# A change to a kernel

A Trainium2 kernel in raw Bass. Each change is traced through the code before it is run; then its result is given, and at the end why.

## The inputs

From the reference program:

~~~python
D_MODEL = 1024
BATCH = 1
SEQ = 128
DEPTH = 2
DEC_BATCH = 1
DEC_SEQ = 128
PAST_LEN = 128
GRID_W = 64
HD = 64
A_HEADS = 8
A_KV_HEADS = 2
A_GROUP = A_HEADS // A_KV_HEADS
WINDOW = 128
BLK = 128
B_HEADS = 4
B_HD = 64
C_HEADS = 8
C_NOPE = 64
C_ROPE = 32
C_V = 64
Q_LORA = 256
KV_LORA = 128
BRANCH_A = A_HEADS * HD
BRANCH_B = B_HEADS * 2 * B_HD
BRANCH_C = C_HEADS * C_V
IN_SPLITS = (A_HEADS * HD, A_KV_HEADS * HD, A_KV_HEADS * HD,
             B_HEADS * 2 * B_HD, B_HEADS * 2 * B_HD, B_HEADS * 2 * B_HD,
             Q_LORA, KV_LORA, C_ROPE, 3 * D_MODEL)
IN_COLS = sum(IN_SPLITS)
N_EXPERTS = 64
TOP_K = 6
N_GROUPS = 8
TOPK_GROUPS = 4
F_EXPERT = 256
F_SHARED = 256
ROUTED_SCALE = 2.5
QBLK = 128
ROPE_BASE = 10000.0
EPS = 1e-6
NEG = -1e30
kernel_name = "hybrid_diffusion_prefix_trunk_step"
~~~

The reference program's inputs, by name, type and shape:

~~~text
x_prompt: float32 [1, 128, 1024]
x_sample: float32 [1, 128, 1024]
cache_swa_k: float32 [1, 2, 128, 2, 64]
cache_swa_v: float32 [1, 2, 128, 2, 64]
cache_dif_k: float32 [1, 2, 128, 4, 2, 64]
cache_dif_v: float32 [1, 2, 128, 4, 128]
cache_mla_ckv: float32 [1, 2, 128, 128]
cache_mla_kpe: float32 [1, 2, 128, 32]
c: float32 [1, 1024]
c_ctx: float32 [1024]
w_mod: float32 [2, 1024, 6144]
b_mod: float32 [2, 6144]
norm_attn_pre: float32 [2, 1024]
norm_attn_post: float32 [2, 1024]
norm_ffn_pre: float32 [2, 1024]
norm_ffn_post: float32 [2, 1024]
w_in: float32 [2, 1024, 5792]
swa_sink: float32 [2, 8]
dif_lq1: float32 [2, 64]
dif_lk1: float32 [2, 64]
dif_lq2: float32 [2, 64]
dif_lk2: float32 [2, 64]
dif_subln: float32 [2, 128]
mla_q_norm: float32 [2, 256]
mla_w_uq: float32 [2, 256, 768]
mla_kv_norm: float32 [2, 128]
mla_w_ukv: float32 [2, 128, 1024]
w_branch_a: float32 [2, 512, 1024]
w_branch_b: float32 [2, 512, 1024]
w_branch_c: float32 [2, 512, 1024]
w_out: float32 [2, 1024, 1024]
router_w: float32 [2, 1024, 64]
router_bias: float32 [2, 64]
moe_w_gate: float32 [2, 64, 1024, 256]
moe_w_up: float32 [2, 64, 1024, 256]
moe_w_down: float32 [2, 64, 256, 1024]
shared_w_gate: float32 [2, 1024, 256]
shared_w_up: float32 [2, 1024, 256]
shared_w_down: float32 [2, 256, 1024]
~~~

## The kernel

This version passes the check below. Parts that the changes do not touch are left out, as marked.

~~~python
import math
from contextlib import ExitStack
import numpy as np
import concourse.bass as bass
from concourse import mybir
from concourse.bass import ds
F32 = mybir.dt.float32
I32 = mybir.dt.int32
U32 = mybir.dt.uint32
ALU = mybir.AluOpType
ACT = mybir.ActivationFunctionType
X = mybir.AxisListType.X
P = 128
D = 1024
KC = D // P
T = 256
# ... lines 17 to 19 left out
EPS = 1e-6
A_HEADS, A_KV, HD = 8, 2, 64
B_HEADS = 4
C_HEADS, C_NOPE, C_ROPE, C_V = 8, 64, 32, 64
C_QK = C_NOPE + C_ROPE
Q_LORA, KV_LORA = 256, 128
N_EXPERTS, N_GROUPS, TOP_K, TOPK_GROUPS, F_EXPERT = 64, 8, 6, 4, 256
# ... lines 27 to 41 left out
MOD_BATCH = 4
L_MOD = (0, 4, 10, 16, 22, 28)
L_QA, L_KVA, L_QD, L_KD, L_VD, L_QC = (8, 9), 14, (15, 20), (21, 26), (27, 32), 33
# ... lines 45 to 55 stand in the diff
def projections_out(job):
    return job + 1 + (job >= 2) + (job >= Z_KVC)
def rope_tables(dim, rows, first):
# ... lines 59 to 62 left out
    cos, sin, swap = np.ones((P, P), np.float32), np.zeros((P, P), np.float32), np.zeros((P, P), np.float32)
# ... lines 64 to 82 left out
def hybrid_layers(nc, a, o):
    with ExitStack() as ctx:
        def sb(name, shape, dt=F32):
            return ctx.enter_context(nc.sbuf_tensor(name, shape, dt))
        def sem(name):
            return ctx.enter_context(nc.semaphore(name))
        PS = ctx.enter_context(nc.psum_tensor("PS", [P, 8, 512], F32))
# ... lines 90 to 95 left out
        ident, ones = cst["ident"], cst["ones"]
# ... lines 97 to 101 left out
        post1 = sb("post1", [P, KC, 2])
        pre2 = sb("pre2", [P, KC, 2])
        post2 = sb("post2", [P, KC, 2])
        sink = sb("sink", [P, A_HEADS])
        nsink = sb("nsink", [P, A_HEADS])
        rbias = sb("rbias", [P, N_EXPERTS])
        lamc = sb("lamc", [P, 2])
        lame = sb("lame", [P, 4])
        subl = sb("subl", [P, 1])
        condE = sb("condE", [P, KC, 2])
        negm = sb("negm", [P, 2, 4])
        psums = sb("psums", [P, 2, 4])
        sinke = sb("sinke", [P, 2, 4])
        prec = sb("prec", [P, 2, 4])
# ... lines 116 to 123 stand in the diff
            if len(dims) == 2:
                return v.rearrange("p (a b) -> p a b", a=dims[0])
            if len(dims) == 3:
                return v.rearrange("p (a b c) -> p a b c", a=dims[0], b=dims[1])
            return v
        gates = view(0, 24, T)
        sq_x = view(0, KC, T)
# ... lines 131 to 139 left out
        qA = view(8192, 4, T)
        qB = view(9216, 4, T)
        qC = view(10240, C_HEADS, T)
        kA = view(12288, 384)
        kB = view(12672, B_HEADS, 384)
# ... lines 145 to 151 left out
        probT = view(21760, 2, 512)
        rope_t = view(20736, 512)
        lam_in = view(21248, 4, HD)
        lam_t = view(21504, 2, HD)
# ... lines 156 to 162 stand in the diff
        aT = view(17280, KC, T)
        sq_a = view(6144, KC, T)
# ... lines 165 to 179 left out
        h2T = view(17408, KC, T)
# ... lines 181 to 188 left out
        def norm_scratch(at, n):
            return [region[:, at + i * n:at + (i + 1) * n] for i in range(3)]
        ring_in = [sem(f"ring_in{i}") for i in range(RING_SLOTS)]
        ring_free = sem("ring_free")
        start_in, consts_in = sem("start_in"), sem("consts_in")
        params_in, weights_in, caches_in, lam_loaded, rw_in = (
            sem("params_in"), sem("weights_in"), sem("caches_in"), sem("lam_loaded"), sem("rw_in"))
        x_ready = sem("x_ready")
        start_tr, cond_exp, cond_ready = sem("start_tr"), sem("cond_exp"), sem("cond_ready")
        params_free, params_tr = sem("params_free"), sem("params_tr")
        mod_done, mod_staged, mod_tr, mod_read, mod_ready = (
            sem("mod_done"), sem("mod_staged"), sem("mod_tr"), sem("mod_read"), sem("mod_ready"))
        sq_ready, ssq_ready, ssq_read, lora_ready = (
# ... lines 202 to 215 stand in the diff
        htok_tr, htok_ready = sem("htok_tr"), sem("htok_ready")
        shared_gu, shared_tanh, shared_hid = sem("shared_gu"), sem("shared_tanh"), sem("shared_hid")
        sel_ready, keys_tr, npass_ready = sem("sel_ready"), sem("keys_tr"), sem("npass_ready")
        xg_set, gw_ready, table_in = sem("xg_set"), sem("gw_ready"), sem("table_in")
        list_ready, list_tr, rows_ready = sem("list_ready"), sem("list_tr"), sem("rows_ready")
        xg_in = [sem(f"xg_in{i}") for i in range(XG)]
        xe_tr, xe_ready, gu_done, tanh_ready, hid_ready, hid_tr, hidT_ready, down_done, og_ready, hot_ready, comb_done = (
            sem("xe_tr"), sem("xe_ready"), sem("gu_done"), sem("tanh_ready"), sem("hid_ready"), sem("hid_tr"),
            sem("hidT_ready"), sem("down_done"), sem("og_ready"), sem("hot_ready"), sem("comb_done"))
        vector_step = sem("vector_step")
        pass_step, expert_step, tail_step, start_step = (
            sem("pass_step"), sem("expert_step"), sem("tail_step"), sem("start_step"))
        state_out, taken = sem("state_out"), sem("taken")
        end_tr, end_ev, y_out = sem("end_tr"), sem("end_ev"), sem("y_out")
# ... lines 230 to 242 left out
        def _(sp):
            passes = sp.alloc_register("sp_passes")
            sp.reg_mov(passes, 0)
            with sp.Fori(0, DEPTH) as l:
                rounds = sp.snap(l * ROUNDS + sp.snap(passes, min_val=0, max_val=8) * PASS_ROUNDS)
                def load(n, dst, src, base=rounds):
                    sp.wait_ge(ring_free, (base + n // RING_SLOTS) * RING_SLOTS + n % RING_SLOTS + 1)
                    sp.dma_start(dst, src).then_inc(ring_in[n % RING_SLOTS], 16)
# ... lines 251 to 364 left out
        def _(pe):
            stage = view(0, 2, D)
            crow = view(2048, D)
            def transpose(out, in_, n=P):
                return pe.transpose(out, in_, ident[0:n, 0:n])
# ... lines 370 to 382 left out
            with pe.Fori(0, DEPTH) as l:
                before_l = pe.snap(passes, min_val=0, max_val=8)
                rounds = pe.snap(l * ROUNDS + before_l * PASS_ROUNDS)
                def arrived(n, base=None):
                    count = (rounds if base is None else base) + (n // RING_SLOTS + 1)
                    pe.wait_ge(ring_in[n % RING_SLOTS], count * 16)
                def sum_squares(n, src, chunks, out, frees=0):
                    before_n = sum(SQ_PARTS[:n])
                    for c in range(chunks):
                        if SQ_PARTS[n] == 4 and c % 2 == 0:
                            pe.wait_ge(sq_ready, l * sum(SQ_PARTS) + (before_n + c // 2 + 1))
                        elif SQ_PARTS[n] == 1 and c == 0:
                            pe.wait_ge(sq_ready, l * sum(SQ_PARTS) + (before_n + 1))
                        last = pe.matmul(out, ones, src[:, c, :], start=(c == 0), stop=(c == chunks - 1))
                        if c == 0 and frees:
                            release(last, frees)
                    return last
# ... lines 400 to 424 left out
                sum_squares(0, sq_x, KC, PS[:, 0, 0:T], frees=1).then_inc(ssq_ready, 1)
# ... lines 426 to 435 left out
                    transpose(PS[:, 3, P:2 * P], st_ckv)
                    transpose(PS[0:C_QK, 3, 2 * P:3 * P], st_kpe).then_inc(prep_done, 1)
# ... lines 438 to 454 stand in the diff
                    w = slot_cols(L_QA[j], 256)
                    for m in range(2):
# ... lines 457 to 463 left out
                    last.then_inc(z_done, 1)
                mod_batch(2, frees=1)
                arrived(L_KVA)
                bank_emptied(2)
# ... lines 468 to 474 left out
                last.then_inc(z_done, 1)
# ... lines 476 to 484 left out
                def project_rows(j, n):
# ... lines 486 to 494 left out
                    last.then_inc(z_done, 1)
# ... lines 496 to 499 left out
                project(Z_QC, L_QC)
                pe.wait_ge(weights_in, (l + 1) * 2 * 16)
                bank_emptied(Z_KVC)
# ... lines 503 to 505 left out
                        release(last)
                for k in range(KC):
# ... lines 508 to 515 stand in the diff
                    if i >= 5:
                        pe.wait_ge(prep_ev, l * PREP_JOBS + i - 4)
                    return 2 + i % 5
                gate_job(0)
                pe.wait_ge(mod_read, l * 3 + 3)
                projected(6)
                for i, src in ((2, qA[:, :, P:T]), (3, qB[:, :, P:T]), (4, kB[:, :, P:T])):
                    b = prep_bank(i)
                    pe.matmul(PS[:, b, :], cst["swap_ab"], src, start=True, stop=True).then_inc(prep_done, 1)
                projected(Z_KVC)
# ... lines 526 to 532 left out
                sum_squares(1, sq_lora, 2, PS[:, 7, 0:T]).then_inc(ssq_ready, 1)
                gate_job(1)
                pe.wait_ge(ssq_read, l * NORMS + 2)
                pe.wait_ge(sq_ready, l * sum(SQ_PARTS) + sum(SQ_PARTS[:3]))
                pe.matmul(PS[:, 7, 0:T], ones, sq_lora[:, 2, :], start=True, stop=True).then_inc(ssq_ready, 1)
# ... lines 538 to 568 left out
                def scores(u):
                    br, t, g = ATT[u]
                    b = 2 + 2 * (u % 2)
                    q0, k0, kn = t * P, t * P, P + t * P
                    if u < 2:
                        pe.wait_ge(prep_ev, l * PREP_JOBS + PREP_JOBS)
                    else:
                        pe.wait_ge(prob_exp, (l * UNITS + u - 1) * 4)
                    n = 4 if t == 0 else 2
                    for i in range(n):
                        if br == "A":
                            h = n * g + i
                            kv, c = h // 4, h % 4
                            last = pe.matmul(PS[:, b, i * kn:(i + 1) * kn], qA[HD * kv:HD * (kv + 1), c, q0:q0 + P],
                                             kA[HD * kv:HD * (kv + 1), k0:k0 + kn], start=True, stop=True)
                        elif br == "B":
                            j, m = divmod(i, 2)
                            h = (n // 2) * g + j
                            last = pe.matmul(PS[:, b + m, j * kn:(j + 1) * kn], qB[HD * m:HD * (m + 1), h, q0:q0 + P],
                                             kB[HD * m:HD * (m + 1), h, k0:k0 + kn], start=True, stop=True)
                        else:
                            h = n * g + i
                            last = pe.matmul(PS[:, b, i * kn:(i + 1) * kn], qC[0:C_QK, h, q0:q0 + P],
                                             kC[0:C_QK, h, k0:k0 + kn], start=True, stop=True)
                    last.then_inc(scores_done, 1)
                def transposes(u):
                    br = ATT[u][0]
                    pe.wait_ge(prob_ready, l * UNITS + u + 1)
                    if u >= 1:
                        pe.wait_ge(probT_ready, l * UNITS + u)
                    for i in range(2 if br == "B" else 4):
                        last = transpose(PS[:, 6, i * P:(i + 1) * P], prob[:, u % 2, i * P:(i + 1) * P])
                    last.then_inc(prob_tr, 1)
                def weighted_values(u):
                    br, t, g = ATT[u]
                    pe.wait_ge(probT_ready, l * UNITS + u + 1)
                    if u >= 1:
                        pe.wait_ge(o_ready, l * UNITS + u)
                    heads = (2 if t == 0 else 1) if br == "B" else (4 if t == 0 else 2)
                    for kt in range(t + 1):
                        for i in range(heads):
                            h = heads * g + i
                            tile = kt + t
                            if br == "A":
                                v = vA[:, tile, (h // 4) * HD:(h // 4 + 1) * HD]
                            elif br == "B":
                                v = vB[:, tile, h * P:(h + 1) * P]
                            else:
                                v = vC[:, tile, h * C_V:(h + 1) * C_V]
                            if br == "B":
                                out = PS[:, 7, i * P:(i + 1) * P]
# ... lines 620 to 644 stand in the diff
                    if n == 0 and j >= 2:
# ... lines 646 to 655 stand in the diff
                                         start=(k == 0), stop=(k == 3))
                        if n == 0 and k == 0 and jj == 0:
# ... lines 658 to 663 stand in the diff
                    for m in range(2):
                        for k in range(KC):
                            if j == 0 and m == 0:
                                pe.wait_ge(merged_ready, l * KC + k + 1)
                            last = pe.matmul(PS[:, 4 + j, m * T:(m + 1) * T], w[:, k, m * P:(m + 1) * P], merged[:, k, :],
                                             start=(k == 0), stop=(k == KC - 1))
# ... lines 670 to 677 stand in the diff
                    for k in range(KC):
                        last = pe.matmul(PS[:, 0, t * N_EXPERTS:(t + 1) * N_EXPERTS], h2T[:, k, t * P:(t + 1) * P], rw[:, k, :],
# ... lines 680 to 683 left out
                for j in range(4):
                    t, half = divmod(j, 2)
                    for c in range(4):
                        last = transpose(PS[:, 4 + j, c * P:(c + 1) * P], h2T[:, 4 * half + c, t * P:(t + 1) * P])
                    last.then_inc(htok_tr, 1)
                for n in range(2):
                    arrived(L_SH + n)
# ... lines 691 to 716 left out
                with pe.Fori(0, npass) as p:
                    q = pe.snap(before_l + p)
                    base = pe.snap(rounds + ROUNDS + p * PASS_ROUNDS)
                    done = pe.snap(q * N_EXPERTS)
# ... lines 721 to 749 left out
                    def transpose_inputs(e, frees=0):
                        pe.wait_ge(xg_in[e % XG], q * (16 * N_EXPERTS // XG) + 16 * (e // XG + 1))
                        if e >= 1:
                            pe.wait_ge(xe_ready, done + e)
# ... lines 754 to 758 left out
                    def combine(e, frees=0):
                        pe.wait_ge(og_ready, done + (e + 1))
                        pe.wait_ge(hot_ready, done + (e + 1))
# ... lines 762 to 778 left out
                    pe.wait_ge(xe_ready, done + 1)
                    gate_up(0, 0)
                    gate_up(0, 1)
                    for e in range(N_EXPERTS):
                        if e + 1 < N_EXPERTS:
                            pe.wait_ge(xe_ready, done + (e + 2))
# ... lines 785 to 790 left out
                            transpose_inputs(e + 2, frees=1)
                        if e >= 1:
# ... lines 793 to 799 stand in the diff
                for c in range(4):
                    last = transpose(PS[:, j, c * P:(c + 1) * P], xT[:, 4 * half + c, t * P:(t + 1) * P])
                last.then_inc(end_tr, 1)
        @block.scalar
        def _(act):
            def bank(b):
                return PS[:, b, :]
            def halves(b):
                return b.rearrange("p (m t) -> p m t", m=2)
            act.wait_ge(start_tr, 5)
            act.activation(condE[:], PS[:, 4, 0:2 * KC].rearrange("p (t k) -> p k t", t=2), ACT.Exp, scale=-1.0).then_inc(cond_exp, 1)
            passes = act.alloc_register("act_passes")
            act.reg_mov(passes, 0)
            with act.Fori(0, DEPTH) as l:
                before_l = act.snap(passes, min_val=0, max_val=8)
                def squares(dst, src):
                    act.activation(dst, src, ACT.Square).then_inc(sq_ready, 1)
# ... lines 817 to 820 left out
                def modulate(call, dst, scale, shift):
                    act.wait_ge(mod_ready, l * 2 + call + 1)
                    for c in range(KC):
                        act.wait_ge(hn_ready, l * 2 * KC + call * KC + c + 1)
                        for t in range(2):
                            act.activation(dst[:, c, t * P:(t + 1) * P], dst[:, c, t * P:(t + 1) * P], ACT.Identity,
                                           scale=scale[:, c, t:t + 1], bias=shift[:, c, t:t + 1]).then_inc(h_ready, 1)
                def projected(j):
                    act.wait_ge(z_done, l * Z_JOBS + j + 1)
                    return bank(j % 2)
                squares_in_parts(sq_x, xT, lambda part: act.wait_ge(x_ready, l * XR + 4 * (part + 1)))
                act.wait_ge(x_ready, (l + 1) * XR)
                def stage_mod(group):
                    act.wait_ge(mod_done, l * 3 + group + 1)
                    act.activation(mod_rows[:, group, :], bank((1, 5, 6)[group]), ACT.Copy).then_inc(mod_staged, 1)
                stage_mod(0)
                modulate(0, hT, pre1, modT[:, 0:KC, :])
                for j in range(2):
                    act.activation(qA[:, 2 * j:2 * j + 2, :], halves(projected(j)), ACT.Copy).then_inc(z_ev, 1)
                b = projected(2)
                act.activation(kA[:, 0:T], b[:, 0:T], ACT.Copy).then_inc(z_ev, 1)
                act.activation(vA[:, 0:2, :], halves(b[:, T:2 * T]), ACT.Copy).then_inc(z_ev, 1)
                for j in (3, 4):
                    if j == 4:
                        stage_mod(1)
                    act.activation(qB[:, 2 * j - 6:2 * j - 4, :], halves(projected(j)), ACT.Copy).then_inc(z_ev, 1)
                for j in (5, 6):
                    act.activation(kB[:, 2 * j - 10:2 * j - 8, 0:T], halves(projected(j)), ACT.Copy).then_inc(z_ev, 1)
                for j in (7, 8):
                    if j == 8:
                        stage_mod(2)
                    act.activation(vB[:, 0:2, (j - 7) * T:(j - 6) * T], halves(projected(j)), ACT.Copy).then_inc(z_ev, 1)
                act.activation(qcT, halves(projected(Z_QC)), ACT.Copy).then_inc(z_ev, 1)
                b = projected(Z_KVC)
                act.activation(kvcT, b[:, 0:T], ACT.Copy).then_inc(z_ev, 1)
                act.activation(kC[0:C_QK, 0, 0:T], b[0:C_QK, T:2 * T], ACT.Copy).then_inc(z_ev, 1)
                act.wait_ge(z_ev, l * projections_out(Z_JOBS - 1) + projections_out(Z_KVC))
                act.wait_ge(mod_tr, l * 3 + 3)
                squares(sq_lora[:, 0:2, :], qcT)
# ... lines 860 to 869 stand in the diff
                    b = 2 + 2 * (u % 2)
                    n, kn = (4, P) if t == 0 else (2, 2 * P)
                    if u >= 2:
                        act.wait_ge(prob_tr, l * UNITS + u - 1)
                    if br == "A":
                        act.activation(sinke[:, u % 2, 0:n], sinke[:, u % 2, 0:n], ACT.Exp).then_inc(sink_exp, 1)
                    for i in range(n):
                        m, j = divmod(i, n // 2)
                        src = PS[:, b + m, j * kn:(j + 1) * kn] if br == "B" else PS[:, b, i * kn:(i + 1) * kn]
                        act.activation(prob[:, u % 2, i * kn:(i + 1) * kn], src, ACT.Exp,
                                       scale=(C_QK if br == "C" else HD) ** -0.5, bias=negm[:, u % 2, i:i + 1],
                                       accum_out=psums[:, u % 2, i:i + 1]).then_inc(prob_exp, 4 // n)
                def copy_probT(u):
                    n = 2 if ATT[u][0] == "B" else 4
                    act.wait_ge(prob_tr, l * UNITS + u + 1)
# ... lines 885 to 900 stand in the diff
                    act.activation(aT[:, 2 * j:2 * j + 2, :], halves(bank(4 + j)), ACT.Copy).then_inc(a_ready, 1)
                    act.wait_ge(a_ready, l * 4 + j + 1)
                    squares(sq_a[:, 2 * j:2 * j + 2, :], aT[:, 2 * j:2 * j + 2, :])
                squares_in_parts(sq_x, xT, lambda part: act.wait_ge(x1_ready, l * 2 * KC + 4 * (part + 1)))
                modulate(1, h2T, pre2, modT[:, 24:32, :])
                act.wait_ge(router_done, l + 1)
                act.activation(r_score, bank(0)[:, 0:2 * N_EXPERTS].rearrange("p (t e) -> p t e", t=2), ACT.Tanh, scale=0.5).then_inc(route_exp, 1)
                for j in range(4):
                    t, half = divmod(j, 2)
                    act.wait_ge(htok_tr, l * 4 + j + 1)
                    act.activation(h2x[:, t, half, 0:HALF], bank(4 + j), ACT.Copy).then_inc(htok_ready, 1)
                act.wait_ge(shared_gu, l * 2 + 1)
                act.activation(ssig, halves(bank(1)), ACT.Tanh, scale=0.5).then_inc(shared_tanh, 1)
# ... lines 914 to 916 left out
                with act.Fori(0, npass) as p:
                    q = act.snap(before_l + p)
                    done = act.snap(q * N_EXPERTS)
                    def take_inputs(e):
                        act.wait_ge(xe_tr, done + (e + 1))
                        act.activation(xe[:, e % 2].rearrange("p k s -> p (k s)"), bank(3), ACT.Copy).then_inc(xe_ready, 1)
                    def half_tanh(e):
                        act.wait_ge(gu_done, done + (e + 1))
                        if e >= 2:
                            act.wait_ge(hid_ready, done + (e - 1))
                        act.activation(th[:, e % 2, :], PS[:, e % 2, 0:P], ACT.Tanh, scale=0.5).then_inc(tanh_ready, 1)
                    def take_out(e):
                        act.wait_ge(down_done, done + (e + 1))
                        if e >= 2:
                            act.wait_ge(comb_done, done + (e - 1))
                        act.activation(og[:, e % 2, :], bank(2), ACT.Copy).then_inc(og_ready, 1)
# ... lines 933 to 945 left out
            for j in range(4):
                t, half = divmod(j, 2)
                act.wait_ge(end_tr, j + 1)
                act.activation(view(0, 2, D)[:, t, half * 512:(half + 1) * 512], bank(j), ACT.Copy).then_inc(end_ev, 1)
        @block.vector
        def _(dve):
            ve = nc.vector
            class Chain:
# ... lines 954 to 960 left out
                def add(self, ins):
                    self.n += 1
                    ins.then_inc(self.semaphore, 1)
# ... lines 964 to 968 left out
            start(ve.tensor_scalar(condE[:], condE[:], 1.0, None, ALU.add))
            start(ve.reciprocal(condE[:], condE[:]))
# ... lines 971 to 976 left out
            with dve.Fori(0, DEPTH) as l:
                before_l = dve.snap(passes, min_val=0, max_val=8)
# ... lines 979 to 989 stand in the diff
                        step(ve.scalar_tensor_tensor(out=t, in0=y, scalar=-0.5, in1=y, op0=ALU.mult, op1=ALU.mult))
                        step(ve.tensor_tensor(t, t, var, ALU.mult))
                        step(ve.scalar_tensor_tensor(out=y, in0=t, scalar=1.5, in1=y, op0=ALU.add, op1=ALU.mult))
                    return y
                def normalise_x(n, dst, src, scratch):
# ... lines 995 to 1002 stand in the diff
                    for c in range(KC):
                        for t in range(2):
                            xs_ = xT[:, c, t * P:(t + 1) * P]
                            ve.scalar_tensor_tensor(out=xs_, in0=a_[:, c, t * P:(t + 1) * P], scalar=post[:, c, t:t + 1], in1=xs_,
                                                    op0=ALU.mult, op1=ALU.add).then_inc(done, 1)
                dve.wait_ge(x_ready, (l + 1) * XR)
                normalise_x(0, hT, PS[:, 0, 0:T], norm_scratch(21760, T))
# ... lines 1010 to 1013 left out
                step(ve.tensor_scalar(subl[:], parT[:, 83:84], lamc[:, 1:2], None, ALU.mult))
                def gain(c0, n=KC):
                    return per_column(parT[:, c0:c0 + n], [P, n, 2], 2)
                def mod_add(group):
                    dve.wait_ge(mod_tr, l * 3 + group + 1)
                    src = PS[:, (1, 5, 6)[group], :].rearrange("p (a b g r) -> p a g b r", a=2, b=2, g=4)
                    for a_ in range(2):
# ... lines 1021 to 1023 left out
                        ins = ve.tensor_tensor(dst, src[:, a_, :, :, 0:2], bias, ALU.add)
                        if a_ == 0:
                            step(ins)
                        else:
                            ins.then_inc(mod_read, 1)
                    dve.wait_ge(mod_read, l * 3 + group + 1)
                mod_add(0)
                ve.scalar_tensor_tensor(out=pre1[:], in0=modT[:, 8:16, :], scalar=1.0, in1=gain(48), op0=ALU.add, op1=ALU.mult).then_inc(mod_ready, 1)
# ... lines 1032 to 1039 left out
                ve.tensor_copy(kC[C_NOPE:C_QK, :, T:T + P], per_column(b[C_NOPE:C_QK, 2 * P:3 * P], [C_ROPE, C_HEADS, P], 1)).then_inc(prep_ev, 1)
# ... lines 1041 to 1047 left out
                ve.tensor_tensor(post1[:], modT[:, 16:24, :], gain(56), ALU.mult).then_inc(mod_ready, 1)
# ... lines 1049 to 1056 left out
                for i, dst in ((2, qA), (3, qB), (4, kB)):
                    b = prep(i).rearrange("p (h s) -> p h s", h=4)
                    rotate(dst[:, :, P:T], b, per_column(cst["cos_ab"], [P, 4, P], 1), per_column(cst["sin_ab"], [P, 4, P], 1), rope4).then_inc(prep_ev, 1)
# ... lines 1060 to 1073 left out
                for i in range(4):
                    b = prep(7 + i)
                    ve.tensor_copy(qC[0:C_QK, 2 * i:2 * i + 2, :], b[0:C_QK, :].rearrange("p (h t) -> p h t", h=2)).then_inc(prep_ev, 1)
                dve.wait_ge(prep_ev, l * PREP_JOBS + 11)
                qk = slice(0, C_QK)
                for i in range(2):
                    b = prep(11 + i)[qk].rearrange("p (h s) -> p h s", h=4)
                    rotate(qC[qk, 4 * i:4 * i + 4, P:T], b, per_column(cst["cos_c"][qk, :], [C_QK, 4, P], 1),
                           per_column(cst["sin_c"][qk, :], [C_QK, 4, P], 1), rope4[qk]).then_inc(prep_ev, 1)
# ... lines 1083 to 1086 left out
                for h in range(C_HEADS):
                    b = prep(14 + h)
                    ve.tensor_copy(kC[0:C_NOPE, h, :], b[0:C_NOPE, 0:384]).then_inc(prep_ev, 1)
# ... lines 1090 to 1100 stand in the diff
                    b = 2 + 2 * (u % 2)
                    n, kn = (4, P) if t == 0 else (2, 2 * P)
                    scale = (C_QK if br == "C" else HD) ** -0.5
                    m = negm[:, u % 2, 0:n]
                    if br == "B":
# ... lines 1106 to 1109 left out
                    if br == "A":
                        ns = nsink[:, n * g:n * g + n]
                        step(ve.scalar_tensor_tensor(out=m, in0=m, scalar=-scale, in1=ns, op0=ALU.mult, op1=ALU.min))
                        ve.tensor_tensor(sinke[:, u % 2, 0:n], m, ns, ALU.subtract).then_inc(negm_ready, 1)
                    else:
                        ve.tensor_scalar(m, m, -scale, None, ALU.mult).then_inc(negm_ready, 1)
                def normalise(u):
                    br, t, g = ATT[u]
                    n, kn = (4, P) if t == 0 else (2, 2 * P)
                    dve.wait_ge(prob_exp, (l * UNITS + u + 1) * 4)
                    s, r = psums[:, u % 2, 0:n], prec[:, u % 2, 0:n]
                    if br == "A":
                        dve.wait_ge(sink_exp, l * 6 + u + 1)
                        step(ve.tensor_tensor(s, s, sinke[:, u % 2, 0:n], ALU.add))
                    step(ve.reciprocal(r, s))
                    if br == "B":
                        step(ve.tensor_scalar(r[:, n // 2:n], r[:, n // 2:n], lame[:, 3:4], None, ALU.mult))
                    pr = prob[:, u % 2, :].rearrange("p (i k) -> p i k", k=kn)
                    ins = ve.tensor_tensor(pr, pr, per_column(r, [P, n, kn], 2), ALU.mult)
                    if br == "B":
                        step(ins)
                        ins = ve.tensor_tensor(prob[:, u % 2, 0:T], prob[:, u % 2, 0:T], prob[:, u % 2, T:2 * T], ALU.add)
                    ins.then_inc(prob_ready, 1)
# ... lines 1133 to 1140 stand in the diff
                    ins.then_inc(o_ready, 1)
                for s in range(UNITS + 3):
                    if s < UNITS:
                        row_maxima(s)
                    if s >= 3:
# ... lines 1146 to 1172 stand in the diff
                    step(ve.memset(v, -FAR))
                dve.wait_ge(route_exp, l + 1)
                step(ve.tensor_scalar(r_score, r_score, 0.5, 0.5, ALU.mult, ALU.add))
                step(ve.tensor_tensor(r_bias, r_score, per_column(rbias[:], both, 1), ALU.add), own=True)
                for t in range(2):
                    for g in range(N_GROUPS):
                        step.add(ve.max(r_top[:, t * N_GROUPS + g, :], r_bias[:, t, 8 * g:8 * g + 8]))
                dve.wait_ge(vector_step, step.base + step.n)
                tops = r_top.rearrange("p (t g) k -> p t g k", t=2)
                step(ve.tensor_tensor(r_gs[:, :, 0:8], tops[:, :, :, 0], tops[:, :, :, 1], ALU.add), own=True)
                for t in range(2):
                    step.add(ve.max(r_g8[:, t, :], r_gs[:, t, 0:8]))
# ... lines 1185 to 1232 left out
                with dve.Fori(0, npass) as p:
                    q = dve.snap(before_l + p)
                    done = dve.snap(q * N_EXPERTS)
# ... lines 1236 to 1247 left out
                    ve.tensor_scalar(row_i, keyT, -2.0, no_row, ALU.mult, ALU.add).then_inc(rows_ready, 1)
                    assert pstep.n == PASS_STEPS, pstep.n
                    def hidden(e):
                        dve.wait_ge(tanh_ready, done + (e + 1))
                        ve.scalar_tensor_tensor(out=act_g, in0=th[:, e % 2, :], scalar=1.0, in1=PS[:, e % 2, 0:P],
                                                op0=ALU.add, op1=ALU.mult).then_inc(expert_step, 1)
                        dve.wait_ge(expert_step, done + (e + 1))
                        ve.scalar_tensor_tensor(out=hid_rows[:, e % 2, :], in0=PS[:, e % 2, P:2 * P], scalar=xg[:, e % XG, HALF + e:HALF + e + 1],
                                                in1=act_g, op0=ALU.mult, op1=ALU.mult).then_inc(hid_ready, 1)
                    def spread(e):
                        if e >= 2:
                            dve.wait_ge(comb_done, done + (e - 1))
                        ve.tensor_scalar(hot[:, e % 2, :], tokkey, keyT[:, e:e + 1], None, ALU.is_equal).then_inc(hot_ready, 1)
                    def copy_hidden(e):
                        dve.wait_ge(hid_tr, done + (e + 1))
                        ve.tensor_copy(hid[:, e % 2, :], PS[:, e % 2, 2 * P:3 * P]).then_inc(hidT_ready, 1)
                    for e in range(N_EXPERTS):
                        hidden(e)
                        spread(e)
# ... lines 1267 to 1273 stand in the diff
def rows_by_partition(w):
    rows, n = w.shape[-2:]
# ... lines 1276 to 1322 left out
def kernel(**inputs):
# ... lines 1324 to 1329 left out
    weights = {name: np.asarray(v) for name, v in inputs.items()}
# ... lines 1331 to 1333 left out
    ins = {name: nc.dram_tensor(f"in_{name}", v.shape, mybir.dt.from_np(v.dtype), kind="ExternalInput").ap()
# ... lines 1335 to 1339 left out
~~~

## The check

Each version is built for the chip and then run in the instruction-level simulator with its race detector on. The run must end, and the outputs must be finite and agree with the reference within bounds. A version can fail by a data race, a semaphore race, a deadlock, NaN or inf, wrong values, a read of memory that it has not written, or a refusal by the build. The simulator fills memory that was never written with NaN and refuses most reads of bytes that still belong to an earlier tile.

## Change 1, to the kernel above

~~~diff
--- before.py
+++ after.py
@@ -45,11 +45,11 @@
 L_GL01, L_UQ, L_GL, L_BR, L_OUT, L_SH = 34, 36, 37, 47, 53, 57
 Z_JOBS, Z_QC, Z_KVC, Z_GL = 23, 9, 10, 11
 PREP_JOBS = 25
-NORMS = 7
-SQ_PARTS = (4, 1, 1, 1, 4, 4, 4)
+NORMS = 6
+SQ_PARTS = (4, 1, 1, 4, 4, 4)
 UNITS = 18
 XR = 2 * KC
-VECTOR_STEPS = 249
+VECTOR_STEPS = 238
 PASS_STEPS = 16
 TAIL_STEPS = 12
 ATT = [(br, t, g) for br in "ABC" for t, n in ((0, 2), (1, 4)) for g in range(n)]
@@ -116,8 +116,10 @@
         sel = sb("sel", [P, 2, N_EXPERTS])
         gatew = sb("gatew", [P, 2, N_EXPERTS])
         npass_i = sb("npass_i", [P, 1], I32)
+        od_ssq = sb("od_ssq", [P, 2 * B_HEADS])
+        od_norm = sb("od_norm", [P, 3, 2 * B_HEADS])
         table = nc.dram_tensor("h2_table", (TABLE_ROWS, ROW), F32, kind="Internal").ap()
-        region = sb("region", [P, 23584])
+        region = sb("region", [P, 23712])
         def view(at, *dims):
             n = math.prod(dims)
             v = region[:, at:at + n]
@@ -156,7 +158,8 @@
         qcn = view(21760, 2, T)
         ckvT = view(22272, 384)
         state = view(22784, 800)
-        sq_od = view(20736, 4, T)
+        od = view(22272, 2 * B_HEADS, P)
+        od_sq = view(23584, P)
         merged = view(12288, KC, T)
         merge_t = view(22272, 2, T)
         rw = view(21760, KC, N_EXPERTS)
@@ -202,14 +205,13 @@
             sem("sq_ready"), sem("ssq_ready"), sem("ssq_read"), sem("lora_ready"))
         hn_ready, h_ready = sem("hn_ready"), sem("h_ready")
         z_done, z_ev = sem("z_done"), sem("z_ev")
-        gate_ready = sem("gate_ready")
         prep_done, prep_ev = sem("prep_done"), sem("prep_ev")
         sink_exp = sem("sink_exp")
         lam_dot, lam_exp = sem("lam_dot"), sem("lam_exp")
         scores_done, negm_ready, prob_exp, prob_ready, prob_tr, probT_ready, pv_done, o_ready = (
             sem("scores_done"), sem("negm_ready"), sem("prob_exp"), sem("prob_ready"), sem("prob_tr"),
             sem("probT_ready"), sem("pv_done"), sem("o_ready"))
-        od_ready = sem("od_ready")
+        od_sum, od_scaled, od_tr, od_ready = sem("od_sum"), sem("od_scaled"), sem("od_tr"), sem("od_ready")
         branch_done, merged_ready = sem("branch_done"), sem("merged_ready")
         wout_done, a_ready, x1_ready = sem("wout_done"), sem("a_ready"), sem("x1_ready")
         router_done, route_exp = sem("router_done"), sem("route_exp")
@@ -438,17 +440,19 @@
                 def bank_emptied(j):
                     if j >= 2:
                         pe.wait_ge(z_ev, l * projections_out(Z_JOBS - 1) + projections_out(j - 2))
-                def project(j, n, releases=1):
-                    arrived(n)
-                    bank_emptied(j)
+                def project(j, n, releases=1, parts=(0, 1)):
+                    if 0 in parts:
+                        arrived(n)
+                        bank_emptied(j)
                     w = slot_cols(n, 256)
-                    for m in range(2):
+                    for m in parts:
                         for k in range(KC):
                             last = pe.matmul(PS[:, j % 2, m * T:(m + 1) * T], w[:, k, m * P:(m + 1) * P], hT[:, k, :],
                                              start=(k == 0), stop=(k == KC - 1))
                             if m == 0 and k == 0 and releases:
                                 release(last)
-                    last.then_inc(z_done, 1)
+                    if 1 in parts:
+                        last.then_inc(z_done, 1)
                 for j in range(2):
                     arrived(L_QA[j])
                     bank_emptied(j)
@@ -508,8 +512,8 @@
                     last = pe.matmul(PS[0:C_QK, 0, T:2 * T], w_kvk[:, k, C_NOPE:C_NOPE + C_QK], hT[:, k, :],
                                      start=(k == 0), stop=(k == KC - 1))
                 last.then_inc(z_done, 1)
-                def gate_job(g):
-                    project(Z_GL + g, L_GL01 + g if g < 2 else L_GL + g - 2, g > 0)
+                def gate_job(g, parts=(0, 1)):
+                    project(Z_GL + g, L_GL01 + g if g < 2 else L_GL + g - 2, g > 0, parts)
                 def projected(j):
                     pe.wait_ge(z_ev, l * projections_out(Z_JOBS - 1) + projections_out(j))
                 def prep_bank(i):
@@ -620,25 +624,13 @@
                             else:
                                 out = PS[HD * (i % 2):HD * (i % 2) + HD, 7, (i // 2) * P:(i // 2 + 1) * P]
                             blk = i * (t + 1) + kt
-                            last = pe.matmul(out, v, probT[:, u % 2, blk * P:(blk + 1) * P], start=(kt == 0), stop=(kt == t),
-                                             skip_group_check=True)
+                            weights = probT[:, u % 2, blk * P:(blk + 1) * P]
+                            if br == "B":
+                                last = pe.matmul(out, weights, v, start=(kt == 0), stop=(kt == t), skip_group_check=True)
+                            else:
+                                last = pe.matmul(out, v, weights, start=(kt == 0), stop=(kt == t), skip_group_check=True)
                     last.then_inc(pv_done, 1)
-                for s in range(UNITS + 2):
-                    if s < UNITS:
-                        scores(s)
-                    if s % 2 == 0 and s // 2 + 4 < 12:
-                        gate_job(s // 2 + 4)
-                    if 1 <= s <= UNITS:
-                        transposes(s - 1)
-                    if s >= 2:
-                        weighted_values(s - 2)
-                pe.wait_ge(sq_ready, l * sum(SQ_PARTS) + sum(SQ_PARTS[:4]))
-                for i in range(2):
-                    last = pe.matmul(PS[:, 4 + i, :], ones, sq_od[:, 2 * i:2 * i + 2, :], start=True, stop=True)
-                last.then_inc(ssq_ready, 1)
-                pe.wait_ge(gate_ready, (l + 1) * 12)
-                order = [(0, 0), (0, 1), (1, 0), (1, 1), (0, 2), (1, 2)] + [(j, n) for j in range(2, KC) for n in range(3)]
-                for j, n in order:
+                def branch_part(j, n):
                     half, jj = divmod(j, 4)
                     b = 2 * (j % 2)
                     src, br = ((qA, 0), (qC, 2), (qB, 1))[n]
@@ -646,10 +638,6 @@
                         pe.wait_ge(merged_ready, l * KC + j - 1)
                     if jj == 0:
                         arrived(L_BR + 3 * half + br)
-                    if n == 0 and j == 0:
-                        pe.wait_ge(o_ready, l * UNITS + UNITS)
-                    if n == 2 and j == 0:
-                        pe.wait_ge(od_ready, l + 1)
                     w = wide(L_BR + 3 * half + br)
                     for k in range(4):
                         last = pe.matmul(PS[:, b + n // 2, (n % 2) * T:(n % 2 + 1) * T], w[:, k, jj * P:(jj + 1) * P], src[:, k, :],
@@ -658,6 +646,35 @@
                             release(last, 1 if half == 0 else 3)
                     if n == 2:
                         last.then_inc(branch_done, 1)
+                for s in range(UNITS + 2):
+                    if s < UNITS:
+                        scores(s)
+                    if s // 2 + 4 < 12:
+                        gate_job(s // 2 + 4, (s % 2,))
+                    if s == UNITS:
+                        pe.wait_ge(z_ev, l * projections_out(Z_JOBS - 1) + projections_out(Z_GL + 11))
+                        branch_part(0, 0)
+                    if 1 <= s <= UNITS:
+                        transposes(s - 1)
+                    if s == UNITS + 1:
+                        branch_part(1, 0)
+                    if s >= 2:
+                        weighted_values(s - 2)
+                pe.wait_ge(od_scaled, l + 1)
+                for h in range(B_HEADS):
+                    for t in range(2):
+                        last = transpose(PS[:, 4 + h // 2, (2 * (h % 2) + t) * P:(2 * (h % 2) + t + 1) * P], od[:, t * B_HEADS + h, :])
+                    if h % 2:
+                        last.then_inc(od_tr, 1)
+                pe.wait_ge(o_ready, l * UNITS + UNITS)
+                for j in range(2):
+                    branch_part(j, 1)
+                pe.wait_ge(od_ready, (l + 1) * 2)
+                for j in range(2):
+                    branch_part(j, 2)
+                for j in range(2, KC):
+                    for n in range(3):
+                        branch_part(j, n)
                 for j in range(4):
                     arrived(L_OUT + j)
                     w = slot_cols(L_OUT + j, 256)
@@ -670,8 +687,8 @@
                             if m == 0 and k == 0:
                                 release(last, 3 if j == 0 else 1)
                     last.then_inc(wout_done, 1)
-                sum_squares(4, sq_a, KC, PS[:, 0, 0:T]).then_inc(ssq_ready, 1)
-                sum_squares(5, sq_x, KC, PS[:, 1, 0:T]).then_inc(ssq_ready, 1)
+                sum_squares(3, sq_a, KC, PS[:, 0, 0:T]).then_inc(ssq_ready, 1)
+                sum_squares(4, sq_x, KC, PS[:, 1, 0:T]).then_inc(ssq_ready, 1)
                 pe.wait_ge(rw_in, (l + 1) * 16)
                 pe.wait_ge(h_ready, (l * 2 * KC + 2 * KC) * 2)
                 for t in range(2):
@@ -793,7 +810,7 @@
                             combine(e - 1, frees=(e + 2 >= N_EXPERTS))
                     combine(N_EXPERTS - 1)
                 pe.reg_add(passes, passes, npass)
-                sum_squares(6, view(0, KC, T), KC, PS[:, 0, 0:T]).then_inc(ssq_ready, 1)
+                sum_squares(5, view(0, KC, T), KC, PS[:, 0, 0:T]).then_inc(ssq_ready, 1)
             pe.wait_ge(x_ready, (DEPTH + 1) * XR)
             for j in range(4):
                 t, half = divmod(j, 2)
@@ -860,10 +877,10 @@
                 squares(sq_lora[:, 2, :], kvcT)
                 act.wait_ge(lam_dot, l + 1)
                 act.activation(lame[:, 0:2], lame[:, 2:4], ACT.Exp).then_inc(lam_exp, 1)
-                def gate_exp(g):
-                    act.activation(gates[:, 2 * g:2 * g + 2, :], halves(projected(Z_GL + g)), ACT.Exp, scale=-1.0).then_inc(z_ev, 1)
+                def gate_tanh(g):
+                    act.activation(gates[:, 2 * g:2 * g + 2, :], halves(projected(Z_GL + g)), ACT.Tanh, scale=0.5).then_inc(z_ev, 1)
                 for g in range(4):
-                    gate_exp(g)
+                    gate_tanh(g)
                 def exponentiate(u):
                     br, t, g = ATT[u]
                     act.wait_ge(negm_ready, l * UNITS + u + 1)
@@ -885,16 +902,24 @@
                     if u >= 2:
                         act.wait_ge(pv_done, l * UNITS + u - 1)
                     act.activation(probT[:, u % 2, 0:n * P], PS[:, 6, 0:n * P], ACT.Copy).then_inc(probT_ready, 1)
+                def square_differences(u):
+                    br, t, g = ATT[u]
+                    act.wait_ge(o_ready, l * UNITS + u + 1)
+                    for i in range(t * B_HEADS + 2 * g, 2 * g + 2) if t == 0 else (B_HEADS + g,):
+                        act.activation(od_sq, od[:, i, :], ACT.Square, accum_out=od_ssq[:, i:i + 1]).then_inc(od_sum, 1)
                 act.wait_ge(prep_ev, l * PREP_JOBS + PREP_JOBS)
                 for s in range(UNITS + 1):
                     if s < UNITS:
                         exponentiate(s)
-                    if s % 2 == 0 and s // 2 + 4 < 12:
-                        gate_exp(s // 2 + 4)
+                    if s % 2 == 1 and s // 2 + 4 < 12:
+                        gate_tanh(s // 2 + 4)
                     if s >= 1:
                         copy_probT(s - 1)
-                act.wait_ge(o_ready, l * UNITS + 12)
-                squares(sq_od, qB)
+                    if 10 <= s <= 15:
+                        square_differences(s - 4)
+                for i in range(2):
+                    act.wait_ge(od_tr, l * 2 + i + 1)
+                    act.activation(qB[:, 2 * i:2 * i + 2, :], halves(bank(4 + i)), ACT.Copy, scale=subl[:, 0:1]).then_inc(od_ready, 1)
                 act.wait_ge(state_out, (l + 1) * 6 * 16)
                 for j in range(4):
                     act.wait_ge(wout_done, l * 4 + j + 1)
@@ -979,11 +1004,13 @@
                 step = Chain(vector_step, l * VECTOR_STEPS)
                 def per_column(v, shape, axis):
                     return v.unsqueeze(axis).broadcast_to(shape)
-                def rstd(n, src, channels, scratch):
+                def rstd(n, src, channels, scratch, eps=EPS):
                     var, y, t = scratch
                     dve.wait_ge(ssq_ready, l * NORMS + n + 1)
-                    ve.tensor_scalar(var, src, 1.0 / channels, EPS, ALU.mult, ALU.add).then_inc(ssq_read, 1)
+                    ve.tensor_scalar(var, src, 1.0 / channels, eps, ALU.mult, ALU.add).then_inc(ssq_read, 1)
                     dve.wait_ge(ssq_read, l * NORMS + n + 1)
+                    return inverse_root(var, y, t)
+                def inverse_root(var, y, t):
                     step(ve.tensor_scalar(t.bitcast(I32), var.bitcast(I32), 1, None, ALU.arith_shift_right))
                     step(ve.tensor_scalar(y.bitcast(I32), t.bitcast(I32), -1.0, float(0x5F3759DF), ALU.mult, ALU.add))
                     for _ in range(3):
@@ -995,8 +1022,8 @@
                     r = rstd(n, src, D, scratch)
                     for c in range(KC):
                         ve.tensor_tensor(dst[:, c, :], xT[:, c, :], r, ALU.mult).then_inc(hn_ready, 1)
-                def add_normalised(n, a_, src, post, scratch, done):
-                    r = rstd(n, src, D, scratch)
+                def add_normalised(n, a_, src, post, scratch, done, eps):
+                    r = rstd(n, src, D, scratch, eps)
                     step(ve.tensor_tensor(a_, a_, per_column(r, [P, KC, T], 1), ALU.mult))
                     add_scaled(a_, post, done)
                 def add_scaled(a_, post, done):
@@ -1090,11 +1117,6 @@
                 for t in range(3):
                     b = prep(22 + t)
                     ve.tensor_copy(vC[:, t, :], b).then_inc(prep_ev, 1)
-                def finish_gate(g):
-                    dve.wait_ge(z_ev, l * projections_out(Z_JOBS - 1) + projections_out(Z_GL + g))
-                    v = gates[:, 2 * g:2 * g + 2, :]
-                    step(ve.tensor_scalar(v, v, 1.0, None, ALU.add))
-                    ve.reciprocal(v, v).then_inc(gate_ready, 1)
                 def row_maxima(u):
                     br, t, g = ATT[u]
                     dve.wait_ge(scores_done, l * UNITS + u + 1)
@@ -1133,8 +1155,13 @@
                 def heads_out(u):
                     br, t, g = ATT[u]
                     dve.wait_ge(pv_done, l * UNITS + u + 1)
-                    q_ = {"A": qA, "B": qB, "C": qC}[br]
-                    if t == 0:
+                    q_ = {"A": qA, "C": qC}.get(br)
+                    if br == "B":
+                        if t == 0 and g == 0:
+                            dve.wait_ge(state_out, (l + 1) * 6 * 16)
+                        i, n = t * B_HEADS + (2 - t) * g, 2 - t
+                        ins = ve.tensor_copy(od[:, i:i + n, :], PS[:, 7, 0:n * P].rearrange("p (h d) -> p h d", h=n))
+                    elif t == 0:
                         ins = ve.tensor_copy(q_[:, 2 * g:2 * g + 2, 0:P], PS[:, 7, 0:T].rearrange("p (h s) -> p h s", h=2))
                     else:
                         ins = ve.tensor_copy(q_[:, g, P:T], PS[:, 7, 0:P])
@@ -1146,27 +1173,27 @@
                         heads_out(s - 3)
                     if 1 <= s <= UNITS:
                         normalise(s - 1)
-                    if s % 2 == 1 and s // 2 + 4 < 12:
-                        finish_gate(s // 2 + 4)
-                    if s % 4 == 0 and 4 <= s <= 16:
-                        finish_gate(s // 4 - 1)
-                r = rstd(3, PS[:, 4:6, :].rearrange("p a b -> p (a b)"), P, norm_scratch(12288, 4 * T))
-                ve.scalar_tensor_tensor(out=qB, in0=qB, scalar=subl[:, 0:1], in1=r.rearrange("p (h t) -> p h t", h=4),
-                                        op0=ALU.mult, op1=ALU.mult).then_inc(od_ready, 1)
-                dve.wait_ge(od_ready, l + 1)
+                    if s == UNITS - 1:
+                        dve.wait_ge(od_sum, (l + 1) * 2 * B_HEADS)
+                        step(ve.tensor_scalar(od_norm[:, 0, :], od_ssq[:], 1.0 / P, EPS, ALU.mult, ALU.add))
+                        r = inverse_root(*[od_norm[:, i, :] for i in range(3)])
+                        ve.tensor_tensor(od, od, per_column(r, [P, 2 * B_HEADS, P], 2), ALU.mult).then_inc(od_scaled, 1)
+                def gated(out, gate, branch):
+                    step(ve.scalar_tensor_tensor(out=out, in0=gate, scalar=1.0, in1=branch, op0=ALU.add, op1=ALU.mult))
+                dve.wait_ge(z_ev, l * projections_out(Z_JOBS - 1) + projections_out(Z_GL + 11))
                 for j in range(KC):
                     dve.wait_ge(branch_done, l * KC + j + 1)
                     b = 2 * (j % 2)
                     m = merged[:, j, :]
-                    step(ve.tensor_tensor(m, PS[:, b, 0:T], gates[:, j, :], ALU.mult))
-                    step(ve.tensor_tensor(merge_t[:, 0, :], PS[:, b, T:2 * T], gates[:, 16 + j, :], ALU.mult))
-                    step(ve.tensor_tensor(merge_t[:, 1, :], PS[:, b + 1, 0:T], gates[:, 8 + j, :], ALU.mult))
+                    gated(m, gates[:, j, :], PS[:, b, 0:T])
+                    gated(merge_t[:, 0, :], gates[:, 16 + j, :], PS[:, b, T:2 * T])
+                    gated(merge_t[:, 1, :], gates[:, 8 + j, :], PS[:, b + 1, 0:T])
                     step(ve.tensor_tensor(m, m, merge_t[:, 0, :], ALU.add))
                     ve.tensor_tensor(m, m, merge_t[:, 1, :], ALU.add).then_inc(merged_ready, 1)
                     dve.wait_ge(merged_ready, l * KC + j + 1)
-                add_normalised(4, aT, PS[:, 0, 0:T], post1, norm_scratch(8192, T), x1_ready)
+                add_normalised(3, aT, PS[:, 0, 0:T], post1, norm_scratch(8192, T), x1_ready, 4 * EPS)
                 dve.wait_ge(x1_ready, (l + 1) * 2 * KC)
-                normalise_x(5, h2T, PS[:, 1, 0:T], norm_scratch(8192, T))
+                normalise_x(4, h2T, PS[:, 1, 0:T], norm_scratch(8192, T))
                 both = [P, 2, N_EXPERTS]
                 FAR = 3.0e38
                 for v in (r_gs[:, :, 8:12], r_mask[:, :, N_EXPERTS:N_EXPERTS + 2]):
@@ -1267,7 +1294,7 @@
                         copy_hidden(e)
                 dve.reg_add(passes, passes, npass)
                 step = Chain(tail_step, l * TAIL_STEPS)
-                r = rstd(6, PS[:, 0, 0:T], D, norm_scratch(15616, T))
+                r = rstd(5, PS[:, 0, 0:T], D, norm_scratch(15616, T))
                 step(ve.tensor_tensor(yT, PS[:, 4:8, :].rearrange("p j (c t) -> p (j c) t", c=2), per_column(r, [P, KC, T], 1), ALU.mult))
                 add_scaled(yT, post2, x_ready)
                 assert step.n == TAIL_STEPS, step.n
~~~

### Trace

1. Hunks in order.
- Constants: NORMS 6, SQ_PARTS drops a 1, VECTOR_STEPS 249 to 238.
- New SBUF od_ssq [P, 8] and od_norm [P, 3, 8]; region grows to 23712 columns.
- Views: sq_od goes; od = view(22272, 8, 128) and od_sq = view(23584, 128) come.
- Semaphores: gate_ready goes; od_sum, od_scaled, od_tr come.
- PE: `project` and `gate_job` take parts; branch B values matmul swaps operands; branch_part(0, 0) and (1, 0) move into the unit loop; eight transposes of od go into banks 4 and 5; sums are renumbered.
- ACT: gates by Tanh; `square_differences`; qB filled from banks 4 and 5.
- DVE: inverse_root split out, eps parameter, finish_gate removed, B heads go to od, scaling of od at s = 17, `gated`, norms renumbered.

2. Step count. Removed: 12 finish_gate steps and the 11 of the old rstd(3) (2 plus 3*3). Added: one tensor_scalar and 11 in inverse_root. `gated` replaces each old step one for one. 249 - 23 + 12 = 238, which matches. SQ_PARTS and the indices 3, 4, 5 agree with NORMS = 6.

3. Gates. tanh(z/2) + 1 equals 2*sigmoid(z), so the merged sum is doubled, and so is aT. The norm over aT uses 4*EPS, which cancels the factor exactly. The old `od_ready` count of 1 per layer becomes 2, from two ACT copies, and PE waits for (l + 1) * 2.

4. Gate schedule. PE at s = 0 runs part 0 of gate 4 (job 15, bank 1), with z_ev of job 13 waited for. At s = 1 it runs part 1 and increments z_done. ACT takes gate 4 at s = 1. Last trip: s = 14 and 15, gate 11, ACT at s = 15. The wait on Z_GL + 11 at s = 18 is met from there. Does ACT at s = 1 need something PE does later? Its copy_probT(0) follows gate 4, whose part 1 precedes transposes(0) on PE, so no cycle.

5. Units. ATT gives A units 0 to 5, B units 6 to 11, C units 12 to 17. od_sum: units 6 and 7 give 2 each, units 8 to 11 give 1 each, 8 in all, the awaited 2 * B_HEADS. square_differences(11) runs at ACT s = 15 and needs heads_out(11), DVE s = 14; DVE waits only at s = 17. No deadlock there.

6. Banks. branch_part(0, 0) writes bank 0 after gate 11 (and so job 22) has been evacuated. branch_part(1, 0) writes bank 2 at s = 19, after transposes(17) waited for prob_ready of unit 17, hence after all exps. The od transposes in banks 4 and 5 come after that as well. Both closed.

7. Addresses of od. Which live views share 22272 to 23296? state is 22784 to 23584: `dve.wait_ge(state_out, (l + 1) * 6 * 16)` stands before the first od write. merge_t, 22272 to 22784, is written only after branch_done, which follows PE's transposes of od. ckvT belongs to the preparation. `probT = view(21760, 2, 512)` covers 21760 to 22784, so probT[:, 1, :] is 22272 to 22784, the same columns as od[:, 0:4, :].

8. Is probT slot 1 live while od is written? Unit 7 is a B unit. ACT runs copy_probT(7): `probT[:, u % 2, 0:n * P]` with n = 2, columns 22272 to 22528. heads_out(6) on DVE, t = 0 and g = 0, gives i = 0, n = 2: it writes od[:, 0:2, :], again 22272 to 22528.

9. Waits on the pair. copy_probT(7) waits for prob_tr of unit 7 and pv_done >= 6 in layer 0. heads_out(6) waits for pv_done >= 7. PE at s = 8 issues transposes(7) and then weighted_values(6). Once transposes(7) is done the ACT copy may start; once weighted_values(6) is done the DVE copy may start. PE's transposes(7) does not wait for the ACT copy, and weighted_values(6) waits only for probT_ready 7 (unit 6) and o_ready 6. Does row_maxima(9), before heads_out(6) on DVE, bring an order? It needs scores(9), which waits for prob_exp of units 0 to 7 only; ACT performs copy_probT(7) after exponentiate(8), later than that. So no wait puts the ACT copy before the DVE one. In the other direction copy_probT(7) needs nothing from heads_out(6). The two engines have separate instruction streams ordered only by semaphores, as the Trainium skill's architecture overview states. The two writes are unordered.

10. Values as well: weighted_values(7) waits for o_ready 7, that is heads_out(6), and for probT_ready 8, so it reads slot 1 after both writers. If the DVE copy lands last, unit 7 multiplies by od instead of probabilities; if the ACT copy lands last, od rows 0 and 1 hold probabilities. Later copy_probT(9), which is ordered after heads_out(6) through pv_done 8, overwrites od 0 and 1 in any case. Wrong numbers follow on every schedule.

11. Remaining places. The swapped matmul gives [token, value channel], a [128, 128] block, legal for bank 7; transposing od back gives channel by token, as qB wants, with subl per partition as the ACT scale. od_sq lies past state's end, free. Repeated writes of od_sq are ACT only, and nothing reads them.

12. Weighing. The overlap of od with probT slot 1 is certain. The unordered writes of copy_probT(7) and heads_out(6) in layer 0 are met before any output comparison, so the race detector should report them first; the wrong values are the second consequence. The expected result is a data race in SBUF.

Verdict before the run: it fails with a data race (chance of passing: 3 in 100).

### Result

The version failed with a data race.

~~~text
RaceCondition: Single-core race (core 0)
WRITE(region) without proper synchronization with prior op WRITE(region) which is Activation instruction #88, but this WRITE is only synchronized with Activation instructions through #85.
Prior Instruction I-6602 : ACT Activation wait:S[pv_done]>=R[Activation_tmp_6554] out=[dt.float32@region_set+22272:[[23712, 128], [1, 256]]] in=[dt.float32@PS_set+3072:[[4096, 128], [1, 256]], 0, 1, 0] func=ActivationFunctionType.Copy  update:S[probT_ready]++1
Current Instruction I-8199 : DVE TensorCopy wait:S[state_out]>=R[DVE_tmp_8196] out=[dt.float32@region_set+22272:[[23712, 128], [1, 256]]] in=[dt.float32@PS_set+3584:[[4096, 128], [1, 256]]]  update:S[o_ready]++1
~~~

## Trying a fix

Steps 7 to 9 found it: at region+22272, width 256, ACT's Activation I-6602 is `copy_probT(7)` into `probT[:, 1]`, and DVE's TensorCopy I-8199 is `heads_out(6)` into `od[:, 0:2, :]`. `od = view(22272, ...)` must leave probT's columns, which end at 22784.

~~~diff
--- before.py
+++ after.py
@@ -120,5 +120,5 @@
         od_norm = sb("od_norm", [P, 3, 2 * B_HEADS])
         table = nc.dram_tensor("h2_table", (TABLE_ROWS, ROW), F32, kind="Internal").ap()
-        region = sb("region", [P, 23712])
+        region = sb("region", [P, 23808])
         def view(at, *dims):
             n = math.prod(dims)
@@ -159,6 +159,6 @@
         ckvT = view(22272, 384)
         state = view(22784, 800)
-        od = view(22272, 2 * B_HEADS, P)
-        od_sq = view(23584, P)
+        od = view(22784, 2 * B_HEADS, P)
+        od_sq = view(12288, P)
         merged = view(12288, KC, T)
         merge_t = view(22272, 2, T)
~~~

`od` now spans 22784 to 23808, clear of probT and behind the state_out wait. `od_sq` takes kA's first 128 columns: ACT writes them after o_ready 7, hence after the A scores, and DVE writes `merged` there after od_sum. The region grows by 96 columns. Risks are the SBUF total, another use of state's columns in a left-out line, such as the next layer's load, and a hidden second fault; the first two look small. Chance of passing: 75 in 100.

The patched version failed with a data race.

~~~text
RaceCondition: Single-core race (core 0)
WRITE(region) without proper synchronization with prior op WRITE(region) which is Activation instruction #96, but this WRITE is only synchronized with Activation instructions through #92.
Prior Instruction I-6626 : ACT Activation wait:S[o_ready]>=R[Activation_tmp_6568] out=[dt.float32@region_set+12288:[[23808, 128], [1, 128]], dt.float32@od_ssq_set:[[8, 128], [1, 1]]] in=[dt.float32@region_set+22784:[[23808, 128], [1, 128]], 0, 1, 0] func=ActivationFunctionType.Square  update:S[od_sum]++1
Current Instruction I-6627 : ACT Activation out=[dt.float32@region_set+12288:[[23808, 128], [1, 128]], dt.float32@od_ssq_set+1:[[8, 128], [1, 1]]] in=[dt.float32@region_set+22912:[[23808, 128], [1, 128]], 0, 1, 0] func=ActivationFunctionType.Square  update:S[od_sum]++1
~~~

### A second try, on top of the first

The first fault is gone: `od` now starts at region+22784, and the run has passed the `heads_out(6)` write that failed before. A second fault, which the first hid, shows. I-6626 and I-6627 are ACT's two Squares of `square_differences(6)`, for `i` 0 and 1. Both write `od_sq`, region+12288, 128 columns, and I-6627 waits for nothing: ACT is known complete only through #92, while I-6626 is #96. The change's loop set this off, wherever `od_sq` lies; step 11 took writes by one engine as ordered. Each Square needs the completion of the one before, which `od_sum` signals. Units 6 to 11 take `i` as 0, 1, 2, 3, 4, 5, 6, 7, so `i` is also the number of earlier Squares in the layer. Waiting inside the loop covers all seven pairs, across units too.

~~~diff
--- before.py
+++ after.py
@@ -907,4 +907,6 @@
                     act.wait_ge(o_ready, l * UNITS + u + 1)
                     for i in range(t * B_HEADS + 2 * g, 2 * g + 2) if t == 0 else (B_HEADS + g,):
+                        if i >= 1:
+                            act.wait_ge(od_sum, l * 2 * B_HEADS + i)
                         act.activation(od_sq, od[:, i, :], ACT.Square, accum_out=od_ssq[:, i:i + 1]).then_inc(od_sum, 1)
                 act.wait_ge(prep_ev, l * PREP_JOBS + PREP_JOBS)
~~~

Each Square now follows the completed one before it, and ACT waits only for its own earlier increments, so no deadlock arises. Between layers, DVE's wait for all 8 and the later `merged` writes bring the order. The build accepted the region's size. What remains is a third hidden fault: a left-out use of state's columns, the qB copies, the moved branch parts, or the next layer's load. That is a moderate risk. Chance of passing: 79 in 100.

The patched version passed the check.

The pass confirms that both reported races are gone; the patched version was not run on a chip. It cures the overlap and keeps the whole change. No run tested the move of `od_sq` to 12288 alone. The `od_sum` wait holds each Square for the one before; as nothing reads `od_sq`, that wait only satisfies the check and changes no value. That `state`'s columns are free for `od` rests partly on left-out lines, as the first forecast concedes. No other printed place needs mending.

## Why change 1 failed

The deciding rule, from the Trainium skill's architecture page, is that engines run in parallel and are ordered only by semaphores. Before the change, B's outputs went to `qB`, and `sq_od` ended at column 21760, where `probT` begins, so the printed lines gave `probT` slot 1 no second writer while the units ran.

The second fault is narrower: the check also asks for a wait or an explicit drain between two ACT writes of the same bytes. Before the change `sq_od` was written once a layer.

A chip would be harmed by the overlap: ACT issues `copy_probT(9)`, which overwrites `od` blocks 0 and 1, before it squares them, whatever the timing. The unread repeats of `od_sq` leave no wrong value for anything to use.

The trace in hindsight. Steps 7 to 9 decided it and hold. The counts of steps 2 and 5, 238 and 8, hold as well.

Step 10's wrong values were never compared, since the run stopped at the race, but they follow from the code. The patched version has neither these nor the race.

Step 11 closed the repeated `od_sq` writes with "ACT only, and nothing reads them". That is true of the data, but the second run shows that it does not satisfy the check; the patched version waits on `od_sum` between them. In step 7 the issue of the state DMAs rests on left-out lines.

To carry over. When a change gives a buffer a new place in a hand-laid region, list every view covering those columns that is still written or read during the new buffer's life, double-buffered slots included, and find the semaphore wait, or chain of waits, that orders each pair. Do the same for a scratch buffer that ACT writes repeatedly: this check asks for the order even if nothing reads it.
